# A change to a kernel

A Trainium2 kernel in Tile. Each change is traced through the code before it is run; then its result is given, and at the end why.

## The inputs

From the reference program:

~~~python
D_MODEL = 1024
BATCH = 1
SEQ = 256
DEPTH = 2
DEC_BATCH = 8
DEC_SEQ = 1
PAST_LEN = 1024
PAGE_SIZE = 128
N_A_LAYERS = DEPTH // 2
N_B_LAYERS = DEPTH - N_A_LAYERS
SSM_GROUP = 16
N_SSM_GROUPS = D_MODEL // SSM_GROUP
SSM_STATE = 64
DT_MIN = 1e-3
DT_MAX = 1e-1
DIL_WINDOWS = (128, 512, 2048)
DIL_RATES = (1, 4, 16)
N_DIL = 3
HEADS_PER_GROUP = 8
HEAD_DIM = 64
ATTN_WIDTH = HEADS_PER_GROUP * HEAD_DIM
D_FF = 2816
EPS = 1e-6
NEG = -1e30
kernel_name = 'yoco_s5_dilated_alibi_macaron'
~~~

The reference program's inputs, by name, type and shape:

~~~text
x_prompt: float32 [1, 256, 1024]
x_sample: float32 [8, 1, 1024]
state_ssm_re: float32 [1, 8, 64, 64]
state_ssm_im: float32 [1, 8, 64, 64]
cache_kv_w128: float32 [8, 128, 2, 8, 64]
cache_kv_w512: float32 [8, 512, 2, 8, 64]
cache_kv_w2048: float32 [8, 1024, 2, 8, 64]
norm_ffn1: float32 [2, 1024]
ffn1_w_in: float32 [2, 1024, 5632]
ffn1_w_out: float32 [2, 2816, 1024]
norm_mix: float32 [2, 1024]
norm_ffn2: float32 [2, 1024]
ffn2_w_in: float32 [2, 1024, 5632]
ffn2_w_out: float32 [2, 2816, 1024]
norm_kv: float32 [1024]
norm_final: float32 [1024]
ssm_log_dt: float32 [1, 64]
ssm_lambda_re: float32 [1, 64, 64]
ssm_lambda_im: float32 [1, 64, 64]
ssm_b_re: float32 [1, 64, 64, 16]
ssm_b_im: float32 [1, 64, 64, 16]
ssm_c_re: float32 [1, 64, 16, 64]
ssm_c_im: float32 [1, 64, 16, 64]
ssm_d: float32 [1, 64, 16]
glu_w: float32 [1, 1024, 2048]
glu_b: float32 [1, 2048]
attn_w_q: float32 [1, 1024, 1536]
attn_w_kv: float32 [1024, 3072]
attn_w_o: float32 [1, 512, 1024]
~~~

## The kernel

This version passes the check below. Parts that the changes do not touch are left out, as marked.

~~~python
import math
import numpy as np
import concourse.bass as bass
from concourse import mybir
F32 = mybir.dt.float32
F32R = mybir.dt.float32r
I32 = mybir.dt.int32
AF = mybir.ActivationFunctionType
ALU = mybir.AluOpType
AX = mybir.AxisListType
PSUM = bass.MemoryType.PSUM
P = 128
KC = 8
NPR = 256
NS = 8
N = NPR + NS
HC = 22
GP = 32
EPS = 1e-6
DIL = (1, 4, 16)
NCACHE = (128, 128, 64)
NKEY = (129, 129, 65)
THIRDS = ((0, 8), (8, 15), (15, 22))
KVQ = (("k", 0), ("q", 0), ("k", 1), ("v", 0), ("q", 1), ("k", 2), ("q", 2), ("v", 1),
       ("k", 3), ("q", 3), ("v", 2), ("v", 3))
PAIR_AT = ((0, 0, 1, 2, 4, 7), (0, 0, 1, 2, 4, 10), (0, 0, 1, 2, 4, 13), (0, 0, 1, 2, 5, 8))
NBLK = 4 * (2 * HC * KC + HC * KC) + 16 * KC + 12 * KC + 24 * KC + 8 * 4
def weight_plan():
    plan = []
    def ffn(which, layer):
        for a, b in THIRDS:
            for i in range(a, b):
                for c in (i, HC + i):
                    plan.append((which + "_w_in", layer, [(k, c) for k in range(KC)]))
            for o in range(KC):
                plan.append((which + "_w_out", layer, [(k, o) for k in range(a, b)]))
    ffn("ffn1", 0)
    for k in range(0, KC, 2):
        plan.append(("glu_w", 0, [(k + i, c) for i in range(2) for c in (0, 8, 1, 9)]))
    for o in range(2, KC):
        for c in (o, 8 + o):
            plan.append(("glu_w", 0, [(k, c) for k in range(KC)]))
    ffn("ffn2", 0)
    ffn("ffn1", 1)
    for kind, j in KVQ:
        for g in range(3):
            c = 4 * g + j if kind == "q" else 8 * g + (4 if kind == "v" else 0) + j
            plan.append(("attn_w_q" if kind == "q" else "attn_w_kv", 0, [(k, c) for k in range(KC)]))
    for o in range(0, KC, 2):
        plan.append(("attn_w_o", 0, [(k, o + i) for i in range(2) for k in range(4)]))
    ffn("ffn2", 1)
    return plan
class Program:
    def __init__(self, tc, I, O):
        self.tc, self.nc, self.I, self.O = tc, tc.nc, I, O
        self.plan = weight_plan()
        self.used = 0
        self.conv = []
        self.raws = []
        self.todo = []
        self.woff = 0
        self.uid = 0
        self.queue = []
    def name(self, s):
        self.uid += 1
        return f"{s}_{self.uid}"
    def T(self, pool, shape, tag, dt=F32, bufs=1):
        return pool.tile(list(shape), dt, tag=tag, name=self.name(tag), bufs=bufs)
    def bank(self, tag):
        return self.ps.tile([P, 512], F32, tag=tag, bufs=self.psb[tag], name=self.name(tag))
    def ts(self, out, a, s1, op0, s2=None, op1=None, eng=None):
        e = eng or self.nc.vector
        if op1 is None:
            e.tensor_scalar(out=out, in0=a, scalar1=s1, scalar2=None, op0=op0)
        else:
            e.tensor_scalar(out=out, in0=a, scalar1=s1, scalar2=s2, op0=op0, op1=op1)
    def stt(self, out, a, s, b, op0, op1):
        self.nc.vector.scalar_tensor_tensor(out=out, in0=a, scalar=s, in1=b, op0=op0, op1=op1)
    def tt(self, out, a, b, op, eng=None):
        (eng or self.nc.vector).tensor_tensor(out=out, in0=a, in1=b, op=op)
    def mul(self, out, a, b, eng=None):
        self.tt(out, a, b, ALU.mult, eng)
    def add(self, out, a, b, eng=None):
        self.tt(out, a, b, ALU.add, eng)
    def sub(self, out, a, b, eng=None):
        self.tt(out, a, b, ALU.subtract, eng)
    def later(self, n, fn):
        self.queue.append([n, fn])
    def tick(self):
        due = []
        for q in self.queue:
            q[0] -= 1
        due = [q for q in self.queue if q[0] < 0]
        self.queue = [q for q in self.queue if q[0] >= 0]
        for _, fn in due:
            fn()
    def load(self):
        n = len(self.raws)
        if n == len(self.plan):
            return
        m = len(self.plan[n][2])
        raw = self.T(self.wp, [P, 1024], "wraw", bufs=3)
        src = self.I["w"][self.woff * P * P:(self.woff + m) * P * P]
        self.nc.sync.dma_start(raw[:, :m * P], src.rearrange("(p f) -> p f", p=P))
        self.woff += m
        self.raws.append(raw)
    def high(self):
        n = len(self.conv)
        if n == len(self.plan):
            return
        m = len(self.plan[n][2]) * P
        hi = self.T(self.wp, [P, 1024], "whi", F32R, bufs=3)
        lo = self.T(self.wp, [P, 1024], "wlo", F32R, bufs=3)
        self.nc.scalar.copy(hi[:, :m], self.raws[n][:, :m])
        self.conv.append([(hi[:, i:i + P], lo[:, i:i + P]) for i in range(0, m, P)])
        self.todo.append((lo[:, :m], self.raws[n][:, :m], hi.bitcast(F32)[:, :m]))
    def low(self):
        for t in self.todo:
            self.sub(*t)
            self.load()
        self.todo = []
    def slab(self, name, layer, blocks):
        n = self.used
        assert self.plan[n] == (name, layer, blocks), (self.plan[n], name, layer, blocks)
        self.used += 1
        self.low()
        return self.conv[n]
    def mm3(self, out, blk, act, first, last):
        nc = self.nc
        wh, wl = blk
        ah, al = act
        nc.tensor.matmul(out, wh, ah, start=first, stop=False)
        nc.tensor.matmul(out, wh, al, start=False, stop=False)
        nc.tensor.matmul(out, wl, ah, start=False, stop=last)
    def block(self, name, layer, c, acts, k0=0, tag="mm"):
        w = self.slab(name, layer, [(k0 + k, c) for k in range(len(acts))])
        pt = self.bank(tag)
        for k, a in enumerate(acts):
            self.mm3(pt[:, :N], w[k], a, k == 0, k == len(acts) - 1)
        self.high()
        return pt
    def pair(self, specs, acts, tag="mm", between=None):
# ... lines 143 to 150 left out
        for pt, w in zip(pts, ws):
            self.mm3(pt[:, :N], w[n - 1], acts[n - 1], False, True)
        self.high()
        self.high()
        return pts
    def split(self, pool, tag, src, scale=None, mid=None):
        nc = self.nc
        hi = self.T(pool, [P, N], tag + "h", F32R)
        lo = self.T(pool, [P, N], tag + "l", F32R)
        if scale is None:
            nc.scalar.copy(hi, src)
            if mid is not None:
                mid()
            self.sub(lo, src, hi.bitcast(F32))
        else:
            nc.scalar.activation(hi, src, AF.Copy, scale=scale)
            self.stt(lo, src, scale, hi.bitcast(F32), ALU.mult, ALU.subtract)
        return hi, lo
    def square(self, c, eng=None):
        nc = self.nc
        if c == 0:
            self.ss = self.T(self.wk, [P, N], "ss")
            nc.scalar.activation(self.ss, self.h[0], AF.Square)
        else:
            sq = self.T(self.wk, [P, N], "sq")
            nc.scalar.activation(sq, self.h[c], AF.Square)
            self.add(self.ss, self.ss, sq, eng or (nc.vector if c == KC - 1 else nc.gpsimd))
    def rsqrt(self, r, ms, n):
        v = self.T(self.wk, [P, n], "t1", bufs=2)
        a = self.T(self.wk, [P, n], "t2", bufs=2)
        self.ts(v, ms, EPS, ALU.add)
        self.ts(a.bitcast(I32), v.bitcast(I32), 1, ALU.logical_shift_right)
        self.ts(r.bitcast(I32), a.bitcast(I32), -1, ALU.mult, 0x5F3759DF, ALU.add)
        for _ in range(3):
            self.mul(a, r, r)
            self.stt(a, a, -0.5, v, ALU.mult, ALU.mult)
            self.stt(r, a, 1.5, r, ALU.add, ALU.mult)
    def norm(self, tag="r", pool=None):
        pt = self.bank("aux")
        self.nc.tensor.matmul(pt[:, :N], self.ones, self.ss, start=True, stop=True)
        r = self.T(pool or self.wk, [P, N], tag)
        self.rsqrt(r, pt[:, :N], N)
        return r
    def hg(self, c, which, tag="hg"):
        g = self.gains[:, which, c:c + 1]
        return self.split(self.act, f"{tag}{c}", self.h[c], g)
    def ffn(self, which, layer, hg, post, norm, filler=iter(())):
# ... lines 198 to 200 left out
        for third, (a, b) in enumerate(THIRDS):
            hid = []
            for i in range(a, b):
                t1 = self.T(self.wk, [P, N], "t1", bufs=2) if r is not None else None
                if i == 0:
# ... lines 206 to 208 left out
                    self.mul(t1, pa[:, :N], r)
                    nc.scalar.activation(t1, t1, AF.Silu)
                    self.low()
                    next(filler, None)
                else:
                    pa = self.block(win, layer, i, hg)
                    self.mul(t1, pa[:, :N], r)
                    nc.scalar.activation(t1, t1, AF.Silu)
                    self.low()
                    next(filler, None)
                    pb = self.block(win, layer, HC + i, hg)
                t2 = self.T(self.wk, [P, N], "t2", bufs=2)
                self.mul(t2, pb[:, :N], r)
                self.mul(t2, t2, t1)
                hid.append(self.split(self.act, f"hid{i - a}", t2, mid=self.low if i < b - 1 else None))
                self.low()
                next(filler, None)
            for o in range(KC):
                if o == 0:
# ... lines 228 to 232 left out
                else:
                    pt = pts[1]
                self.stt(self.h[o], pt[:, :N], 0.5, self.h[o], ALU.mult, ALU.add)
                if third == 2:
                    post(o)
                self.low()
                next(filler, None)
    def build(self):
        tc, nc, I = self.tc, self.nc, self.I
        self.psb = {"mm": 4, "aux": 4}
        with (
            tc.tile_pool(name="const", bufs=1) as self.cp,
            tc.tile_pool(name="weights", bufs=1) as self.wp,
            tc.tile_pool(name="acts", bufs=1) as self.act,
            tc.tile_pool(name="work", bufs=1) as self.wk,
            tc.tile_pool(name="ps", bufs=1, space=PSUM) as self.ps,
            tc.manual_schedule(),
        ):
            self.gains = self.cp.tile([P, 8, KC], F32, name="gains")
            nc.scalar.dma_start(self.gains, I["gains"])
            hx = []
            for k in range(2):
                t = self.act.tile([P, KC // 2, N], F32, name=f"h{k}")
                nc.scalar.dma_start(t, I["x"][:, 4 * k:4 * k + 4])
                hx.append(t)
            self.h = [hx[c // 4][:, c % 4] for c in range(KC)]
            self.load()
            self.ones = self.cp.tile([P, P], F32, name="ones")
            nc.vector.memset(self.ones, 1.0 / 1024.0)
            self.ident = self.cp.tile([P, P], F32, name="ident")
            with tc.tile_pool(name="s5", bufs=1) as self.s5:
                self.s5_load()
                fill = self.s5_build()
                self.load()
                self.load()
                hg = []
                for c in range(KC):
                    if c in (1, 3, 5):
                        self.high()
                    hg.append(self.hg(c, 0))
                    self.low()
                for c in range(KC):
                    self.square(c, nc.vector)
                nc.sync.dma_start(self.ident, I["ident"])
                def post(o):
                    self.square(o)
                    if o in (2, 3):
                        self.s5_up(o - 2)
                self.ffn("ffn1", 0, hg, post, self.norm, fill)
                for _ in fill:
                    pass
                hg = self.s5_mixer()
            nxt, kvt = [], []
            with tc.tile_pool(name="kvp", bufs=1) as self.kv:
                def post(o):
                    self.square(o)
                    nxt.append(self.hg(o, 3))
                    g = self.gains[:, 4, o:o + 1]
                    kvt.append(self.split(self.kv, f"hkv{o}", self.h[o], g))
                def norm():
                    self.rkv = self.norm("rkv", self.kv)
                    return self.rkv
                self.ffn("ffn2", 0, hg, post, self.norm)
                hg, nxt2 = nxt, []
                def post(o):
                    self.square(o)
                    nxt2.append(self.hg(o, 5))
                self.attn_load()
                self.ffn("ffn1", 1, hg, post, norm)
                hg = self.attention(nxt2, kvt)
            hy = []
            def post(o):
                self.square(o)
                hy.append(self.T(self.act, [P, N], f"hg{o}h"))
                nc.scalar.activation(hy[o], self.h[o], AF.Copy, scale=self.gains[:, 7, o:o + 1])
            self.ffn("ffn2", 1, hg, post, self.norm)
            r = self.norm()
            for c in range(KC):
                self.mul(hy[c], hy[c], r, nc.gpsimd if c in (2, 5) else None)
                (nc.sync if c % 2 else nc.scalar).dma_start(self.O["y"][:, c], hy[c])
    def s5_load(self):
        nc, I, s5 = self.nc, self.I, self.s5
        self.prm = s5.tile([P, 3, GP], F32, name="prm")
        nc.sync.dma_start(self.prm, I["ssm"])
        self.G = [s5.tile([P, GP, 4, 32], F32, name=f"G{j}") for j in range(2)]
        self.Tm = s5.tile([P, GP, 4, 32], F32, name="Tm")
        for t in self.G:
            nc.vector.memset(t, 0.0)
        self.glub = s5.tile([P, 16], F32, name="glub")
        nc.sync.dma_start(self.glub, I["glub"])
        self.s0 = s5.tile([P, 2, GP, NS], F32, name="s0")
        nc.sync.dma_start(self.s0, I["s0"])
        self.fins = s5.tile([P, 2, GP, NS], F32, name="fins")
        self.inj = [s5.tile([P, GP, P], F32, name=f"inj{j}") for j in range(2)]
        self.rot = [s5.tile([P, GP, 64], F32, name=f"rot{j}") for j in range(2)]
        self.fin = s5.tile([P, 2, GP], F32, name="fin")
        self.ap = [s5.tile([P, GP, 5], F32, name=f"ap{j}") for j in range(2)]
        self.mag4 = s5.tile([P, GP], F32, name="mag4")
        self.ur = [None] * KC
    def fma(self, out, a, s, b, op0, op1, eng):
        self.ts(out, a, s, op0, eng=eng)
        self.tt(out, out, b, op1, eng)
    def exp(self, out, x, tmp, e):
        a, b, c = tmp[:3]
        self.ts(a, x, -87.0, ALU.max, 88.0, ALU.min, e)
        self.ts(b, a, 1.4426950408889634, ALU.mult, 12582912.0, ALU.add, e)
        self.ts(b, b, -12582912.0, ALU.add, eng=e)
        self.fma(c, b, -0.693359375, a, ALU.mult, ALU.add, e)
        self.fma(a, b, 2.12194440e-4, c, ALU.mult, ALU.add, e)
        self.ts(c, a, 1.0 / 5040, ALU.mult, eng=e)
        for k in (1.0 / 720, 1.0 / 120, 1.0 / 24, 1.0 / 6, 0.5, 1.0):
            self.fma(c, c, k, a, ALU.add, ALU.mult, e)
        self.ts(c, c, 1.0, ALU.add, eng=e)
        self.ts(a.bitcast(I32), b, 127.0, ALU.add, 8388608.0, ALU.mult, e)
        self.mul(out, c, a, e)
    def sincos(self, s, c, x, tmp, e):
        nc = self.nc
        C1, C2, C3 = 6.28125, 1.93500518798828125e-3, 3.01991598195675e-7
        for out, shift, add in ((s, 0.0, 0.0), (c, 0.25, math.pi / 2)):
            k, y, z = tmp
            self.ts(k, x, 1.0 / (2 * math.pi), ALU.mult, shift, ALU.add, e)
            self.ts(k, k, 12582912.0, ALU.add, eng=e)
            self.ts(k, k, -12582912.0, ALU.add, eng=e)
            self.fma(y, k, -C1, x, ALU.mult, ALU.add, e)
            self.fma(z, k, -C2, y, ALU.mult, ALU.add, e)
            self.fma(y, k, -C3, z, ALU.mult, ALU.add, e)
            if add:
                self.ts(y, y, add, ALU.add, eng=e)
            self.ts(y, y, -3.1415925, ALU.max, 3.1415925, ALU.min, e)
            nc.scalar.activation(out, y, AF.Sin)
    def cmul(self, o, a, b, t, eng=None):
        self.mul(t[0], a[0], b[0], eng)
        self.mul(t[1], a[1], b[1], eng)
        self.sub(o[0], t[0], t[1], eng)
        self.mul(t[0], a[0], b[1], eng)
        self.mul(t[1], a[1], b[0], eng)
        self.add(o[1], t[0], t[1], eng)
    def s5_build(self):
        nc, I, s5 = self.nc, self.I, self.s5
        pg = nc.gpsimd
        sm = lambda n: s5.tile([P, GP], F32, name=self.name(n))
        li, lr, ldt = self.prm[:, 1], self.prm[:, 0], self.prm[:, 2]
        scr = self.T(s5, [P, 16, GP], "A")
        t = [scr[:, k] for k in range(3)]
        t2 = [scr[:, k] for k in range(10, 13)]
        dt, x, am, den = (scr[:, k] for k in range(3, 7))
        cc = [scr[:, 7 + k] for k in range(2)]
        mag = sm("mag")
        u = [sm("u") for _ in range(2)]
        self.exp(dt, ldt, t, pg)
        self.mul(x, li, dt, pg)
        self.sincos(u[1], u[0], x, t2, pg)
        self.mul(x, lr, dt, pg)
        self.exp(mag, x, t, pg)
        self.mul(den, lr, lr, pg)
        self.mul(t[0], li, li, pg)
        self.add(den, den, t[0], pg)
        yield
        ap = self.ap
        for j in range(2):
            pg.memset(ap[j][:, :, 0], 1.0 - j)
            self.mul(ap[j][:, :, 1], mag, u[j], pg)
        nc.vector.reciprocal(den, den)
        for k in (2, 3, 4):
            self.cmul([ap[j][:, :, k] for j in range(2)], [ap[j][:, :, k - 1] for j in range(2)],
                      [ap[j][:, :, 1] for j in range(2)], t, pg)
        nap = s5.tile([P, GP, 5], F32, name="nap")
        self.ts(nap, ap[1], -1.0, ALU.mult, eng=pg)
        self.ts(am, ap[0][:, :, 1], -1.0, ALU.add, eng=pg)
        for o, (y0, y1, op) in enumerate(((am, ap[1][:, :, 1], ALU.add), (ap[1][:, :, 1], am, ALU.subtract))):
            self.mul(t[0], y0, lr, pg)
            self.mul(t[1], y1, li, pg)
            self.tt(t[0], t[0], t[1], op, pg)
            self.mul(cc[o], t[0], den, pg)
        yield
        qn = self.T(s5, [P, 2, 4, GP], "D0")
        qr = self.T(s5, [P, 2, 4, GP], "dec")
        self.ccs = s5.tile([P, 2, GP], F32, name="ccs")
        for j in range(2):
            nc.scalar.copy(qn[:, j, 3], cc[j])
            nc.scalar.copy(self.ccs[:, j], cc[j])
        for k in (1, 2, 3):
            self.cmul([qn[:, j, 3 - k] for j in range(2)], cc, [ap[j][:, :, k] for j in range(2)], t, pg)
        yield
        for q in range(4):
            for k in range(4):
                nc.scalar.copy(qr[32 * k:32 * k + 32, :, q], qn[32 * q:32 * q + 32, :, k])
            if q % 2:
                yield
        e = [u, [sm("e") for _ in range(2)]]
        tp = [sm("tp") for _ in range(2)]
        for k in range(2):
            self.cmul(e[1], e[0], e[0], tp, pg)
            e = e[::-1]
        rot = self.rot
        for j in range(2):
            pg.memset(rot[j][:, :, 0], 1.0 - j)
        self.mul(t[0], mag, mag, pg)
        self.mul(self.mag4, t[0], t[0], pg)
        pg.memset(self.Tm, 0.0)
        yield
        def rotation():
            e_, m = e, 1
            while m < 64:
                n = min(GP, 256 // m)
                for g in range(0, GP, n):
                    gs = slice(g, g + n)
                    big = [self.T(s5, [P, 256], f"P{j}", bufs=1) for j in range(2)]
                    eb = [e_[0][j][:, gs, None].to_broadcast([P, n, m]) for j in range(2)]
                    self.cmul([rot[j][:, gs, m:2 * m] for j in range(2)], [rot[j][:, gs, 0:m] for j in range(2)], eb,
                              [b[:, :n * m].rearrange("p (a b) -> p a b", b=m) for b in big], pg)
                if m < 32:
                    self.cmul(e_[1], e_[0], e_[0], tp, pg)
                    e_ = e_[::-1]
                m *= 2
                yield
            big = [self.T(s5, [P, GP, NS], f"P{j}", bufs=1) for j in range(2)]
            ab = [ap[j][:, :, 1, None].to_broadcast([P, GP, NS]) for j in range(2)]
            self.cmul([self.fins[:, j] for j in range(2)], [self.s0[:, j] for j in range(2)], ab, big, pg)
            yield
        rots = rotation()
        bbz2 = [[self.T(s5, [P, 4, 32], f"B{i}{j}", bufs=1) for j in range(2)] for i in range(2)]
        g02 = [[self.T(s5, [P, 4, 32], f"C{i}{j}", bufs=1) for j in range(2)] for i in range(2)]
        ni = self.T(s5, [P, 4, 4, 32], "A", bufs=1)
        dd = s5.tile([P, KC, 32], F32, name="dd")
        nc.sync.dma_start(dd, I["dd"])
        for z in (*bbz2[0], *bbz2[1], *g02[0], *g02[1], ni):
            pg.memset(z, 0.0)
        hv = ((slice(0, 64), slice(0, 16)), (slice(64, 128), slice(16, 32)))
        src = {}
        def fetch(c, *names):
            for n in names if c < KC else ():
                src[n] = self.T(s5, {"br": [P, 2, 4, 4, 16], "bc": [P, 4, 4, 16]}[n], n)
                nc.sync.dma_start(src[n], I[n][c])
        fetch(0, "br", "bc")
        def matrices(c):
            bbz, g0 = bbz2[c % 2], g02[c % 2]
            gs = slice(4 * c, 4 * c + 4)
            br, bc = src["br"], src["bc"]
            tn = [self.T(s5, [P, 4, 4, 16], f"D{k}", bufs=1) for k in range(2)]
            qb = [qr[:, j, :, gs, None].to_broadcast([P, 4, 4, 16]) for j in range(2)]
            for o, op in enumerate((ALU.subtract, ALU.add)):
                self.mul(tn[0], br[:, o], qb[0])
                self.mul(tn[1], br[:, 1 - o], qb[1])
                nv = ni.rearrange("p g b t -> p b g t")
                for k in range(2):
                    bs = slice(2 * k, 2 * k + 2)
                    self.tt(nv[:, bs, :, 16 * k:16 * k + 16], tn[0][:, bs], tn[1][:, bs], op)
                nc.vector.transpose(self.inj[o][:, gs].rearrange("p g q -> p (g q)"),
                                    ni.rearrange("p g b t -> p (g b t)"))
                yield
            fetch(c + 1, "br")
            tg = [self.T(s5, [P, 4, 4, 16], f"P{k}", bufs=1) for k in range(2)]
            cr, ci = (bc[:, k, :, None, :].to_broadcast([P, 4, 4, 16]) for k in (2, 3))
            pr, pi, npi = (z[:, gs, 1:5, None].to_broadcast([P, 4, 4, 16]) for z in (ap[0], ap[1], nap))
            for o, (y0, y1) in enumerate(((pr, pi), (npi, pr))):
                self.mul(tg[0], cr, y0, pg)
                self.mul(tg[1], ci, y1, pg)
                for ps_, cs in hv:
                    self.sub(self.G[o][ps_, gs, :, cs], tg[0][ps_], tg[1][ps_], pg)
            for ps_, cs in hv:
                nc.scalar.copy(g0[0][ps_, :, cs], bc[ps_, 2])
                nc.scalar.mul(g0[1][ps_, :, cs], bc[ps_, 3], -1.0)
            yield
            tb = [z.rearrange("p a b c -> p (a b c)")[:, :64].rearrange("p (a b) -> p a b", b=16) for z in tg]
            cb = [self.ccs[:, j, gs, None].to_broadcast([P, 4, 16]) for j in range(2)]
            for o, op in enumerate((ALU.subtract, ALU.add)):
                self.mul(tb[0], bc[:, o], cb[0], pg)
                self.mul(tb[1], bc[:, 1 - o], cb[1], pg)
                for ps_, cs in hv:
                    self.tt(bbz[o][ps_, :, cs], tb[0][ps_], tb[1][ps_], op, pg)
            fetch(c + 1, "bc")
            yield
        def lags(c):
            bbz, g0 = bbz2[c % 2], g02[c % 2]
            gs = slice(4 * c, 4 * c + 4)
            kp = self.bank("aux")
            for part in range(2):
                for o in range(2):
                    for j in range(4):
                        if part == 0:
                            out, rhs = kp[32 * j:32 * j + 32, 0:32], g0[o][:, j]
                        else:
                            out = kp[32 * j:32 * j + 32, 32:128]
                            rhs = self.G[o][:, 4 * c + j, 0:3].rearrange("p a b -> p (a b)")
                        nc.tensor.matmul(out, bbz[o][:, j], rhs, start=(o == 0), stop=(o == 1),
                                         tile_position=(0, 32 * j))
            ks = self.T(self.wk, [P, 4, 32], "sq", bufs=1)
            self.add(ks[:, 0], kp[:, 0:32], dd[:, c])
            nc.vector.tensor_copy(ks[:, 1:4], kp[:, 32:128].rearrange("p (a b) -> p a b", b=32))
            yield
            for j in range(4):
                for s in range(4):
                    nc.scalar.copy(self.Tm[32 * s:32 * s + 32, c * 4 + j, s:4], ks[32 * j:32 * j + 32, 0:4 - s])
            yield
        def spread(c):
            m = matrices(c) if c < KC else iter(())
            g = lags(c - 1) if c else iter(())
            for n in range(6):
                next(m, None)
                next(g, None)
                if n in (1, 3):
                    next(rots, None)
                yield
        for c in range(KC + 1):
            yield from spread(c)
    def s5_up(self, c):
        nc = self.nc
        h, g = self.h[c], self.gains[:, 1, c:c + 1]
        if c == 0:
            self.upk = [self.T(self.s5, [P, 4, 80], f"P{j}") for j in range(2)]
            self.selb = {}
            for t in self.upk:
                nc.gpsimd.memset(t, 0.0)
        up = self.upk[c % 2]
        self.ts(up[:, :, 8:72], h[:, :NPR].rearrange("p (m s) -> p s m", s=4), g, ALU.mult)
        self.ts(up[:, 0, 0:8], h[:, NPR:], g, ALU.mult)
        self.ts(up[:, 3, 72:80], h[:, NPR:], g, ALU.mult)
    def s5_sel(self, c, tag):
        nc, up = self.nc, self.upk[c % 2]
        pt = self.selb[c] = self.bank(tag)
        for j in range(4):
            for s in range(4):
                nc.tensor.matmul(pt[32 * s:32 * s + 32, j * 80:j * 80 + 80], self.ident[:, 32 * j:32 * j + 32],
                                 up[:, s], start=True, stop=True, tile_position=(0, 32 * s))
    def s5_scale(self, c, rr):
        u = self.ur[c] = self.T(self.act, [P, 4, 80], f"hg{c}h")
        self.mul(u, self.selb.pop(c)[:, :320].rearrange("p (a b) -> p a b", b=80),
                 rr[:, None, :].to_broadcast([P, 4, 80]))
    def s5_mixer(self):
        nc, wk, s5 = self.nc, self.wk, self.s5
        pg = nc.gpsimd
# ... lines 565 to 567 left out
        pg.memset(sp, 1.0)
        nc.vector.tensor_copy(sp[:, :, 8:72], self.ss[:, :NPR].rearrange("p (m s) -> p s m", s=4))
        for s, c0 in ((0, 0), (3, 72)):
            nc.vector.tensor_copy(sp[:, s, c0:c0 + 8], self.ss[:, NPR:])
        pt = self.bank("aux")
        for s in range(4):
# ... lines 574 to 578 left out
        rr = s5.tile([P, 80], F32, name="rr")
        self.rsqrt(rr, pt[:, :80], 80)
        self.s5_scale(0, rr)
        NB = 2
# ... lines 583 to 585 left out
        def stage_v(c):
# ... lines 587 to 594 left out
            C, S = rot[0][:, gs], rot[1][:, gs]
            tmp = [self.T(wk, [P, 4, 64], f"t{1 + k % 2}", bufs=2) for k in range(4)]
            self.mul(tmp[0], v[0][:, :, 0:64], C)
            self.mul(tmp[1], v[1][:, :, 0:64], S)
            self.add(tmp[0], tmp[0], tmp[1], pg)
            self.mul(tmp[2], v[1][:, :, 0:64], C)
            self.mul(tmp[3], v[0][:, :, 0:64], S)
            self.sub(tmp[2], tmp[2], tmp[3], pg)
            for o in range(2):
                self.add(self.fins[:, o, gs], self.fins[:, o, gs], v[o][:, :, 64:72])
            dec = self.T(s5, [P, 4, 64], "dec")
            nc.scalar.copy(dec, self.mag4[:, gs, None].to_broadcast([P, 4, 64]))
            pg.memset(dec[:, :, 0], 0.0)
            st[c] = tmp, dec
        def stage_scan(c):
            tmp, dec = st.pop(c)
            z = self.T(s5, [P, 2, 4, 64], "A")
            for o in range(2):
                nc.vector.tensor_tensor_scan(
                    out=z[:, o].rearrange("p a b -> p (a b)"), data0=dec.rearrange("p a b -> p (a b)"),
                    data1=tmp[2 * o].rearrange("p a b -> p (a b)"), initial=0.0, op0=ALU.mult, op1=ALU.add)
            st[c] = z
        def stage_x(c):
            z = st.pop(c)
            gs = slice(4 * c, 4 * c + 4)
            C, S = rot[0][:, gs], rot[1][:, gs]
            x = [self.T(s5, [P, 4, 74], f"{'DP'[c % 2]}{o}") for o in range(2)]
            for o in range(2):
                nc.scalar.copy(x[o][:, :, 0:8], self.s0[:, o, gs])
                pg.memset(x[o][:, :, 8], 0.0)
            xr, xi = (x[o][:, :, 9:73] for o in range(2))
# ... lines 626 to 631 left out
            for o in range(2):
                nc.scalar.copy(self.fin[:, o, gs], x[o][:, :, 72])
            st[c] = x
        def stage_y(c):
# ... lines 636 to 653 left out
        def stage_g(c, part=0):
            if c == 0:
                glu.extend(self.bank("mm") for _ in range(2 * NB))
            if c % 2 == 0:
                self.gw = self.slab("glu_w", 0, cols(c))
            w = self.gw[4 * (c % 2):4 * (c % 2) + 4]
            for i in range(2 * NB):
                self.mm3(glu[i][:, :N], w[i], acc[c], c == 0, c == KC - 1)
            if c % 2:
                self.high()
                self.low()
        def out(o, pv, pz):
            t1 = self.T(wk, [P, N], "t1", bufs=2)
            t2 = self.T(wk, [P, N], "t2", bufs=2)
            self.ts(t2, pz[:, :N], self.glub[:, 8 + o:9 + o], ALU.add)
            nc.scalar.activation(t2, t2, AF.Tanh, scale=0.5)
            self.ts(t1, pv[:, :N], self.glub[:, o:o + 1], ALU.add, 0.5, ALU.mult)
            self.stt(t1, t2, 1.0, t1, ALU.add, ALU.mult)
            self.add(self.h[o], self.h[o], t1)
            self.square(o)
            hg.append(self.hg(o, 2))
            self.low()
        ys = {}
        for t in range(KC + 2):
            if 1 <= t <= KC:
                stage_x(t - 1)
            if t >= 2:
                acc.append(self.split(self.act, f"hid{t - 2}", ys.pop(t - 2)))
            if t < KC:
                stage_v(t)
            if 1 <= t <= KC:
                ys[t - 1] = stage_y(t - 1)
            for c in ((1, 2, 3), (4, 5), (6, 7))[t] if t < 3 else ():
                self.s5_scale(c, rr)
# ... lines 688 to 692 left out
            if t < KC:
                stage_scan(t)
        nc.sync.dma_start(self.O["sp"], self.fin)
        nc.sync.dma_start(self.O["ss"], self.fins)
        specs = lambda o: [("glu_w", 0, o, 0), ("glu_w", 0, 8 + o, 0)]
        w7 = self.gw
        def last():
            for i in range(2 * NB):
                self.mm3(glu[i][:, :N], w7[4 + i], acc[7], False, True)
            self.high()
        p2 = self.pair(specs(2), acc, "aux", last)
        for o in range(NB):
# ... lines 705 to 709 left out
    def attn_load(self):
        nc, I, kv = self.nc, self.I, self.kv
        self.bias = kv.tile([P, 1152], F32, name="bias")
        nc.sync.dma_start(self.bias, I["bias"])
        self.sbias = kv.tile([P, 323], F32, name="sbias")
        nc.sync.dma_start(self.sbias, I["sbias"])
        self.dmask = kv.tile([P, 8, 64], F32, name="dmask")
        nc.sync.dma_start(self.dmask, I["dmask"])
        self.sel = kv.tile([P, 4], F32, name="sel")
        nc.sync.dma_start(self.sel, I["sel"])
        self.SS = [kv.tile([P, 323], F32, name=f"SS{q}") for q in range(2)]
        self.vs = kv.tile([P, 4, 3, NS], F32, name="vs")
        self.pn = kv.tile([P, 4, 3, NS], F32, name="pn")
        self.pr = kv.tile([P, 2, 3, 4], F32, name="pr")
# ... lines 724 to 727 left out
    def load_k(self, j):
        nc, kv, I = self.nc, self.kv, self.I
        for q in range(2):
            for g in range(3):
                t = self.T(kv, [P, 4, NKEY[g]], f"kc{g}", bufs=2)
                nc.sync.dma_start(t, I[f"kc{g}"][j, q])
                self.kc[j, q, g] = t
    def load_v(self, n):
        nc, kv, I = self.nc, self.kv, self.I
        q, i = divmod(n, 3)
        v = self.T(kv, [P, 4, 512], "vc", bufs=3)
        src = I[f"vc{(0, 1, 2)[i]}"][:, 4 * q:4 * q + 4]
        nc.sync.dma_start(v[:64] if i == 2 else v, src)
        self.vc.append(v)
    def kvq(self, kind, g, j, acts, t):
        nc, kv = self.nc, self.kv
        if kind == "q":
            pt = self.block("attn_w_q", 0, 4 * g + j, acts)
            x = self.T(kv, [P, N], f"q{g}", bufs=2)
            self.stt(x, pt[:, :N], 0.125, self.rq, ALU.mult, ALU.mult)
            self.low()
            t[kind, g] = x
# ... lines 750 to 754 left out
        self.low()
        nc.sync.dma_start(self.O["kv"][b], x)
        if kind == "k":
            t[kind, g] = x
            return
        nc.gpsimd.tensor_copy(self.vs[:, j, g], x[:, NPR:])
        def tokens():
            vt = self.T(kv, [P, 2, P], f"vt{g}", bufs=2)
            z = self.bank("aux")
            for k in range(2):
                nc.tensor.transpose(z[:, k * P:(k + 1) * P], x[:, k * P:(k + 1) * P], self.ident)
            nc.scalar.copy(vt, z[:, :256].rearrange("p (a b) -> p a b", b=P))
            t[kind, g] = vt
        self.later(1, tokens)
    def sample_q(self, j, t):
        nc, kv = self.nc, self.kv
        qb = t["qb"] = self.T(kv, [P, 3, NS, 32], "qb")
        nc.gpsimd.memset(qb, 0.0)
        for g in range(3):
            for k in range(2):
                ps_ = slice(64 * k, 64 * k + 64)
                nc.gpsimd.tensor_copy(qb[ps_, g, :, 2 * j + k], t["q", g][ps_, NPR:])
            for q in range(2):
                nc.gpsimd.tensor_copy(self.kc[j, q, g][:, :, 128 if g == 0 else 0],
                                      t["k", g][:, NPR + 4 * q:NPR + 4 * q + 4])
    def sample_scores(self, j, t):
        nc = self.nc
        for q in range(2):
            pt = self.bank("aux")
            for g, c0 in enumerate((0, 194, 129)):
                kc = self.kc.pop((j, q, g))
                for b in range(4):
                    nc.tensor.matmul(pt[32 * b:32 * b + 32, c0:c0 + NKEY[g]], t["qb"][:, g, 4 * q + b], kc[:, b],
                                     start=True, stop=True, tile_position=(0, 32 * b))
            self.add(self.SS[q], self.sbias if j == 0 else self.SS[q], pt[:, :323])
        if j < 3:
            self.load_k(j + 1)
    def softmax(self, *ss):
        nc, kv = self.nc, self.kv
        ms = [self.T(kv, [P, 1], "m", bufs=4) for _ in ss]
        ls = [self.T(kv, [P, 1], "l", bufs=4) for _ in ss]
        for s, m, l in zip(ss, ms, ls):
            nc.vector.tensor_reduce(out=m, in_=s, axis=AX.X, op=ALU.max, negate=True)
            nc.scalar.activation(s, s, AF.Exp, bias=m, accum_out=l)
        for s, l in zip(ss, ls):
            nc.vector.reciprocal(l, l)
            self.ts(s, s, l, ALU.mult)
    def scores(self, j, k, t):
        nc, kv = self.nc, self.kv
# ... lines 804 to 813 left out
        s0 = self.T(kv, [P, 384], "S0", bufs=2)
        self.stt(s1[:, 0:512], self.bias[:, 0:512], sl, b0[:, :512], ALU.mult, ALU.add)
        self.stt(s1[:, 512:768], self.bias[:, 512:768], sl, b1[:, :256], ALU.mult, ALU.add)
        self.stt(s0, self.bias[:, 768:1152], sl, b2[:, :384], ALU.mult, ALU.add)
        self.softmax(s1, s0)
        t["p", k] = s1, s0
    def turn(self, k, t):
        nc, kv = self.nc, self.kv
        s1, s0 = t["p", k]
        pt = self.T(kv, [P, 3, 384], "PT", bufs=3)
        for g in range(3):
            z = self.bank("aux")
            nc.tensor.transpose(z[:, 0:128], s0[:, g * P:(g + 1) * P], self.ident)
            for kk in range(2):
                nc.tensor.transpose(z[:, 128 + kk * P:256 + kk * P],
                                    s1[:, g * 256 + kk * P:g * 256 + (kk + 1) * P], self.ident)
            (nc.vector.tensor_copy if g == 1 else nc.scalar.copy)(pt[:, g], z[:, :384])
        t["pt", k] = pt
    def values(self, j, t):
# ... lines 833 to 842 left out
        hi, lo = self.mg[j]
        nc.scalar.copy(hi[:, :NPR], z[:, :NPR])
        self.sub(lo[:, :NPR], z[:, :NPR], hi.bitcast(F32)[:, :NPR])
    TILES = ((0, 128), (195, 128), (130, 64))
    NEW = (128, 194, 129)
    def sample_probs(self):
        nc = self.nc
        self.softmax(*self.SS)
        for q in range(2):
            for g, c in enumerate(self.NEW):
                self.ts(self.pr[:, q, g], self.sel, self.SS[q][:, c:c + 1], ALU.mult)
    def sample_turn(self):
        nc, kv = self.nc, self.kv
        self.spT = []
        for q in range(2):
            z = self.bank("aux")
            for i, (c0, n) in enumerate(self.TILES):
                nc.tensor.transpose(z[:n, i * P:(i + 1) * P], self.SS[q][:, c0:c0 + n], self.ident)
            pT = self.T(kv, [P, 384], "spT", bufs=2)
            nc.scalar.copy(pT[:, 0:256], z[:, 0:256])
# ... lines 863 to 872 left out
    def sample_values(self, q):
        nc, kv = self.nc, self.kv
        o = self.bank("aux")
        for i, (c0, n) in enumerate(self.TILES):
            v = self.vc[3 * q + i]
            for b in range(4):
                nc.tensor.matmul(o[32 * b:32 * b + 32, :], self.spT[q][:n, i * P + 32 * b:i * P + 32 * b + 32],
                                 v[:n, b], start=(i == 0), stop=(i == 2), tile_position=(0, 32 * b))
            if q == 0:
                self.load_v(3 + i)
        om = self.om[q] = self.T(kv, [P, 8, 64], "om", bufs=2)
        self.mul(om, o.rearrange("p (a b) -> p a b", b=64), self.dmask)
# ... lines 885 to 907 left out
        def head_pair(j, at):
            for n, fn in zip(at, (lambda: self.scores(j, 0, t[j]), lambda: self.sample_q(j, t[j]),
                                  lambda: self.sample_scores(j, t[j]),
                                  lambda: (self.turn(0, t[j]), self.scores(j, 1, t[j])),
                                  lambda: self.turn(1, t[j]), lambda: self.values(j, t[j]))):
                self.later(n, fn)
# ... lines 914 to 988 left out
def _pair(a):
    a = a.reshape((GP, 2, 64) + a.shape[2:])
    a = np.moveaxis(a, 0, 2)
    return a.reshape((P, GP) + a.shape[3:])
def _arrays(v):
    A = dict(_tables())
# ... lines 995 to 1003 left out
    bc = [_pair(v["ssm_b_re"][0]), _pair(v["ssm_b_im"][0]),
          _pair(v["ssm_c_re"][0].transpose(0, 2, 1)), _pair(v["ssm_c_im"][0].transpose(0, 2, 1))]
    A["bc"] = np.stack(bc, 1).reshape(P, 4, KC, 4, 16).transpose(2, 0, 1, 3, 4)
    br = np.stack(bc[:2], 0).reshape(2, 4, 32, KC, 4, 16).transpose(3, 2, 0, 1, 4, 5)
    A["br"] = np.tile(br, (1, 4, 1, 1, 1, 1))
# ... lines 1009 to 1022 left out
_OUT = {"y": (P, KC, N), "kv": (24, P, N), "sp": (P, 2, GP), "ss": (P, 2, GP, NS)}
def kernel(**inputs):
# ... lines 1025 to 1030 left out
    I = {k: nc.dram_tensor(f"in_{k}", a.shape, mybir.dt.from_np(a.dtype), kind="ExternalInput").ap()
         for k, a in arrays.items()}
    I["w"] = nc.dram_tensor("in_w", (NBLK * P * P,), F32, kind="ExternalInput").ap()
    O = {k: nc.dram_tensor(f"out_{k}", s, F32, kind="ExternalOutput").ap() for k, s in _OUT.items()}
# ... lines 1035 to 1051 left out
    def unpair(a):
        a = a.reshape((2, 64, GP) + a.shape[2:])
        return np.moveaxis(a, 2, 0).reshape((64, 64) + a.shape[3:])
# ... lines 1055 to 1062 left out
~~~

## The check

Each version is built for the chip and then run in the instruction-level simulator with its race detector on. The run must end, and the outputs must be finite and agree with the reference within bounds. A version can fail by a data race, a semaphore race, a deadlock, NaN or inf, wrong values, a read of memory that it has not written, or a refusal by the build. The simulator fills memory that was never written with NaN and refuses most reads of bytes that still belong to an earlier tile. Tile gives a tile its slot at its first write; tiles of one tag take their slots in the order in which the code first writes them, while other ready work may be reordered; a deadlock over slots is found when the kernel is built.

## Change 1, to the kernel above

~~~diff
--- before.py
+++ after.py
@@ -23,6 +23,7 @@
 THIRDS = ((0, 8), (8, 15), (15, 22))
 KVQ = (("k", 0), ("q", 0), ("k", 1), ("v", 0), ("q", 1), ("k", 2), ("q", 2), ("v", 1),
        ("k", 3), ("q", 3), ("v", 2), ("v", 3))
+PARAM_STEPS = 8
 PAIR_AT = ((0, 0, 1, 2, 4, 7), (0, 0, 1, 2, 4, 10), (0, 0, 1, 2, 4, 13), (0, 0, 1, 2, 5, 8))
 NBLK = 4 * (2 * HC * KC + HC * KC) + 16 * KC + 12 * KC + 24 * KC + 8 * 4
 def weight_plan():
@@ -248,6 +249,7 @@
             tc.tile_pool(name="ps", bufs=1, space=PSUM) as self.ps,
             tc.manual_schedule(),
         ):
+            nc.scalar.preload_act_table(AF.Silu)
             self.gains = self.cp.tile([P, 8, KC], F32, name="gains")
             nc.scalar.dma_start(self.gains, I["gains"])
             hx = []
@@ -256,24 +258,26 @@
                 nc.scalar.dma_start(t, I["x"][:, 4 * k:4 * k + 4])
                 hx.append(t)
             self.h = [hx[c // 4][:, c % 4] for c in range(KC)]
-            self.load()
             self.ones = self.cp.tile([P, P], F32, name="ones")
             nc.vector.memset(self.ones, 1.0 / 1024.0)
             self.ident = self.cp.tile([P, P], F32, name="ident")
             with tc.tile_pool(name="s5", bufs=1) as self.s5:
+                self.prm = self.s5.tile([P, 3, GP], F32, name="prm")
+                nc.sync.dma_start(self.prm, I["ssm"])
+                for _ in range(3):
+                    self.load()
                 self.s5_load()
+                nc.sync.dma_start(self.ident, I["ident"])
                 fill = self.s5_build()
-                self.load()
-                self.load()
+                next(fill)
                 hg = []
                 for c in range(KC):
-                    if c in (1, 3, 5):
-                        self.high()
                     hg.append(self.hg(c, 0))
                     self.low()
-                for c in range(KC):
+                    if c in (0, 2, 4):
+                        self.high()
                     self.square(c, nc.vector)
-                nc.sync.dma_start(self.ident, I["ident"])
+                next(fill)
                 def post(o):
                     self.square(o)
                     if o in (2, 3):
@@ -312,12 +316,8 @@
                 (nc.sync if c % 2 else nc.scalar).dma_start(self.O["y"][:, c], hy[c])
     def s5_load(self):
         nc, I, s5 = self.nc, self.I, self.s5
-        self.prm = s5.tile([P, 3, GP], F32, name="prm")
-        nc.sync.dma_start(self.prm, I["ssm"])
         self.G = [s5.tile([P, GP, 4, 32], F32, name=f"G{j}") for j in range(2)]
         self.Tm = s5.tile([P, GP, 4, 32], F32, name="Tm")
-        for t in self.G:
-            nc.vector.memset(t, 0.0)
         self.glub = s5.tile([P, 16], F32, name="glub")
         nc.sync.dma_start(self.glub, I["glub"])
         self.s0 = s5.tile([P, 2, GP, NS], F32, name="s0")
@@ -345,21 +345,18 @@
         self.ts(c, c, 1.0, ALU.add, eng=e)
         self.ts(a.bitcast(I32), b, 127.0, ALU.add, 8388608.0, ALU.mult, e)
         self.mul(out, c, a, e)
-    def sincos(self, s, c, x, tmp, e):
-        nc = self.nc
+    def wrap(self, y, x, shift, add, tmp, e):
         C1, C2, C3 = 6.28125, 1.93500518798828125e-3, 3.01991598195675e-7
-        for out, shift, add in ((s, 0.0, 0.0), (c, 0.25, math.pi / 2)):
-            k, y, z = tmp
-            self.ts(k, x, 1.0 / (2 * math.pi), ALU.mult, shift, ALU.add, e)
-            self.ts(k, k, 12582912.0, ALU.add, eng=e)
-            self.ts(k, k, -12582912.0, ALU.add, eng=e)
-            self.fma(y, k, -C1, x, ALU.mult, ALU.add, e)
-            self.fma(z, k, -C2, y, ALU.mult, ALU.add, e)
-            self.fma(y, k, -C3, z, ALU.mult, ALU.add, e)
-            if add:
-                self.ts(y, y, add, ALU.add, eng=e)
-            self.ts(y, y, -3.1415925, ALU.max, 3.1415925, ALU.min, e)
-            nc.scalar.activation(out, y, AF.Sin)
+        k, z = tmp
+        self.ts(k, x, 1.0 / (2 * math.pi), ALU.mult, shift, ALU.add, e)
+        self.ts(k, k, 12582912.0, ALU.add, eng=e)
+        self.ts(k, k, -12582912.0, ALU.add, eng=e)
+        self.fma(y, k, -C1, x, ALU.mult, ALU.add, e)
+        self.fma(z, k, -C2, y, ALU.mult, ALU.add, e)
+        self.fma(y, k, -C3, z, ALU.mult, ALU.add, e)
+        if add:
+            self.ts(y, y, add, ALU.add, eng=e)
+        self.ts(y, y, -3.1415925, ALU.max, 3.1415925, ALU.min, e)
     def cmul(self, o, a, b, t, eng=None):
         self.mul(t[0], a[0], b[0], eng)
         self.mul(t[1], a[1], b[1], eng)
@@ -374,51 +371,63 @@
         li, lr, ldt = self.prm[:, 1], self.prm[:, 0], self.prm[:, 2]
         scr = self.T(s5, [P, 16, GP], "A")
         t = [scr[:, k] for k in range(3)]
-        t2 = [scr[:, k] for k in range(10, 13)]
+        t2 = [scr[:, k] for k in range(10, 12)]
+        ys = [scr[:, k] for k in range(12, 14)]
         dt, x, am, den = (scr[:, k] for k in range(3, 7))
         cc = [scr[:, 7 + k] for k in range(2)]
         mag = sm("mag")
         u = [sm("u") for _ in range(2)]
+        nc.vector.memset(self.G[0], 0.0)
+        pg.memset(self.G[1], 0.0)
         self.exp(dt, ldt, t, pg)
         self.mul(x, li, dt, pg)
-        self.sincos(u[1], u[0], x, t2, pg)
-        self.mul(x, lr, dt, pg)
-        self.exp(mag, x, t, pg)
         self.mul(den, lr, lr, pg)
         self.mul(t[0], li, li, pg)
         self.add(den, den, t[0], pg)
+        self.wrap(ys[1], x, 0.0, 0.0, t2, pg)
+        self.wrap(ys[0], x, 0.25, math.pi / 2, t2, pg)
+        self.mul(x, lr, dt, pg)
+        self.exp(mag, x, t, pg)
         yield
+        nc.vector.reciprocal(den, den)
+        for j in range(2):
+            nc.scalar.activation(u[j], ys[j], AF.Sin)
         ap = self.ap
         for j in range(2):
             pg.memset(ap[j][:, :, 0], 1.0 - j)
             self.mul(ap[j][:, :, 1], mag, u[j], pg)
-        nc.vector.reciprocal(den, den)
-        for k in (2, 3, 4):
-            self.cmul([ap[j][:, :, k] for j in range(2)], [ap[j][:, :, k - 1] for j in range(2)],
-                      [ap[j][:, :, 1] for j in range(2)], t, pg)
-        nap = s5.tile([P, GP, 5], F32, name="nap")
-        self.ts(nap, ap[1], -1.0, ALU.mult, eng=pg)
         self.ts(am, ap[0][:, :, 1], -1.0, ALU.add, eng=pg)
         for o, (y0, y1, op) in enumerate(((am, ap[1][:, :, 1], ALU.add), (ap[1][:, :, 1], am, ALU.subtract))):
             self.mul(t[0], y0, lr, pg)
             self.mul(t[1], y1, li, pg)
             self.tt(t[0], t[0], t[1], op, pg)
             self.mul(cc[o], t[0], den, pg)
-        yield
+        for k in (2, 3, 4):
+            self.cmul([ap[j][:, :, k] for j in range(2)], [ap[j][:, :, k - 1] for j in range(2)],
+                      [ap[j][:, :, 1] for j in range(2)], t, pg)
         qn = self.T(s5, [P, 2, 4, GP], "D0")
+        tq = [self.T(s5, [P, 3, GP], f"P{j}") for j in range(2)]
         qr = self.T(s5, [P, 2, 4, GP], "dec")
         self.ccs = s5.tile([P, 2, GP], F32, name="ccs")
+        self.cmul([qn[:, j, 1:4] for j in range(2)], [cc[j][:, None].to_broadcast([P, 3, GP]) for j in range(2)],
+                  [ap[j][:, :, 1:4].rearrange("p g k -> p k g") for j in range(2)], tq, pg)
         for j in range(2):
-            nc.scalar.copy(qn[:, j, 3], cc[j])
-            nc.scalar.copy(self.ccs[:, j], cc[j])
-        for k in (1, 2, 3):
-            self.cmul([qn[:, j, 3 - k] for j in range(2)], cc, [ap[j][:, :, k] for j in range(2)], t, pg)
-        yield
+            pg.tensor_copy(qn[:, j, 0], cc[j])
+            pg.tensor_copy(self.ccs[:, j], cc[j])
+        nap = s5.tile([P, GP, 5], F32, name="nap")
+        self.ts(nap, ap[1], -1.0, ALU.mult, eng=pg)
+        src = {}
+        def fetch(c, *names):
+            for n in names if c < KC else ():
+                src[n] = self.T(s5, {"br": [P, 2, 4, 4, 16], "bc": [P, 4, 4, 16]}[n], n)
+                nc.sync.dma_start(src[n], I[n][c])
+        fetch(0, "br", "bc")
+        for _ in range(PARAM_STEPS):
+            yield
         for q in range(4):
             for k in range(4):
-                nc.scalar.copy(qr[32 * k:32 * k + 32, :, q], qn[32 * q:32 * q + 32, :, k])
-            if q % 2:
-                yield
+                nc.scalar.copy(qr[32 * (3 - k):32 * (3 - k) + 32, :, q], qn[32 * q:32 * q + 32, :, k])
+            yield
         e = [u, [sm("e") for _ in range(2)]]
         tp = [sm("tp") for _ in range(2)]
         for k in range(2):
@@ -430,7 +439,6 @@
         self.mul(t[0], mag, mag, pg)
         self.mul(self.mag4, t[0], t[0], pg)
         pg.memset(self.Tm, 0.0)
-        yield
         def rotation():
             e_, m = e, 1
             while m < 64:
@@ -441,11 +449,12 @@
                     eb = [e_[0][j][:, gs, None].to_broadcast([P, n, m]) for j in range(2)]
                     self.cmul([rot[j][:, gs, m:2 * m] for j in range(2)], [rot[j][:, gs, 0:m] for j in range(2)], eb,
                               [b[:, :n * m].rearrange("p (a b) -> p a b", b=m) for b in big], pg)
+                    if m > 2:
+                        yield
                 if m < 32:
                     self.cmul(e_[1], e_[0], e_[0], tp, pg)
                     e_ = e_[::-1]
                 m *= 2
-                yield
             big = [self.T(s5, [P, GP, NS], f"P{j}", bufs=1) for j in range(2)]
             ab = [ap[j][:, :, 1, None].to_broadcast([P, GP, NS]) for j in range(2)]
             self.cmul([self.fins[:, j] for j in range(2)], [self.s0[:, j] for j in range(2)], ab, big, pg)
@@ -459,12 +468,6 @@
         for z in (*bbz2[0], *bbz2[1], *g02[0], *g02[1], ni):
             pg.memset(z, 0.0)
         hv = ((slice(0, 64), slice(0, 16)), (slice(64, 128), slice(16, 32)))
-        src = {}
-        def fetch(c, *names):
-            for n in names if c < KC else ():
-                src[n] = self.T(s5, {"br": [P, 2, 4, 4, 16], "bc": [P, 4, 4, 16]}[n], n)
-                nc.sync.dma_start(src[n], I[n][c])
-        fetch(0, "br", "bc")
         def matrices(c):
             bbz, g0 = bbz2[c % 2], g02[c % 2]
             gs = slice(4 * c, 4 * c + 4)
@@ -528,14 +531,17 @@
         def spread(c):
             m = matrices(c) if c < KC else iter(())
             g = lags(c - 1) if c else iter(())
-            for n in range(6):
+            for n in range(5):
                 next(m, None)
-                next(g, None)
-                if n in (1, 3):
+                if n:
+                    next(g, None)
+                if n == 4:
                     next(rots, None)
                 yield
         for c in range(KC + 1):
             yield from spread(c)
+        for _ in rots:
+            yield
     def s5_up(self, c):
         nc = self.nc
         h, g = self.h[c], self.gains[:, 1, c:c + 1]
~~~

### Trace

**Step 1. The hunks, in order.**
- Adds constant `PARAM_STEPS = 8`.
- `nc.scalar.preload_act_table(AF.Silu)` is issued first on ScalarE.
- `build`: `prm` is created and loaded there. Three `load()` calls (tag `wraw`) precede `s5_load`, and the `ident` DMA moves up. `next(fill)` runs before and after the `c` loop; `high()` moves to after `low()` at c = 0, 2, 4; `square` joins the loop.
- `s5_load`: loses `prm` and the `G` memsets.
- `sincos` becomes `wrap`, without the Sin.
- `s5_build`: `t2` is scr 10-11 and `ys` is 12-13; G is memset here; Sin follows the first yield. `qn` (tag `D0`) is indexed by k; new `tq` uses tags `P0`, `P1`; `fetch` moves up; eight yields are added; the `qr` loop yields four times.
- `rotation`: yields per group when m > 2.
- `spread`: five steps, `lags` from n = 1, `rots` at n = 4; a drain of `rots` follows.

**Step 2. Preload.** The call names no tile and writes no tensor. The Trainium skill ("ScalarE: Activation LUTs") says the back end puts a table load before each activation that needs one, so a later `Sin` or `Copy` does not depend on this preload. Its builder signature is not printed; nothing visible contradicts the call.

**Step 3. Weights.** Do the three `wraw` slots survive? Loads 0, 1, 2 fill them. At c=0 `low()` sees an empty `todo`, then `high()` queues slab 0. At c=1 `low()` subtracts from raw 0 and only then calls `load()` for raw 3, which reuses slot 0. c=2 queues slab 1, c=3 drains it; c=4 queues slab 2, c=5 drains it. At the end `conv` has 3 entries and `raws` has 6, which matches the earlier 1/3/5 form. `whi` and `wlo` have 3 slots, and a fourth `high()` comes only inside `ffn`, after a block's matmuls. The order holds.

**Step 4. Squares.** `square(0)` writes `ss`; each later `sq` (one slot) is read by its `add` before the next is written. All eight land before the ffn norm.

**Step 5. First segment of fill.** `prm` is written by its DMA before `next(fill)`. `self.G` exists from `s5_load`, and both halves are fully memset before any `G` sub-write or `lags` read. `exp` gives dt; x = li*dt; `den` uses t[0]. `wrap` computes k, y = x - k*C1, z = y - k*C2, y = z - k*C3, with y a distinct scratch row (12 or 13), so nothing aliases. x is overwritten by `self.mul(x, lr, dt, pg)` after both wraps on the same queue, with Tile tracking the overlap. Shift 0 goes to ys[1], shift 0.25 plus pi/2 to ys[0]; `activation(u[j], ys[j], AF.Sin)` gives u[0] = cos and u[1] = sin, as before.

**Step 6. Second segment.** `den` is inverted on VectorE before `cc` multiplies by it. `ap` column 1 is written before `am` and `cc` read it. Powers 2 to 4 use t after `cc` has finished with it, and `cc` sits in rows 7 and 8. `nap` covers all five columns, since columns 0 to 4 are written by then. None of these operands is in PSUM, so the gpsimd engine may take them.

**Step 7. qn and qr.** Shapes: out `qn[:, j, 1:4]` is [P,3,32]; `cc[j][:, None]` broadcasts to [P,3,32]; `ap[:, :, 1:4]` rearranged is [P,3,32]; `tq` is [P,3,32]. So qn[k] = cc*ap^k, with k=0 from the tensor_copy. Is the order still that of `matrices`? Old: qn[k] = cc*ap^(3-k) copied to block k. New: index k goes to block 3-k, so block b holds power 3-b. Identical, k=0 included: block 3 gets cc.

**Step 8. Single-slot tags.** `scr` (16*32*4 = 2048 bytes) and `ni` (also 2048) share `A`; the last scr use, `self.mul(t[0], mag, mag, pg)` and the mag4 product, precedes the `ni` memset. `qn` in `D0` is last read in the q loop, before `matrices` writes `tn`. `qr` in `dec` lives through all of `matrices`; `dec` is next taken in `stage_v`, after the fill drain. `tq` is 384 bytes in a tag that already holds 1280.

**Step 9. spread against P tags.** `matrices` at n=0 and 1 makes inj, n=2 allocates `tg`, n=3 reads it through `tb`, n=4 is the end. `rots` takes `P0`/`P1` only at n=4, after the last `tb` read, and each `big` is used up before its yield. `lags(c-1)` runs at n=1 (bank, matmuls, `ks`) and n=2 (Tm copies) with the opposite parity of bbz and g0. `matrices` needs four steps and gets five. `fetch(c+1,"br")` follows the last `br` read, and `fetch(c+1,"bc")` follows the bbz products. The c=8 trip runs lags(7) to its end.

**Step 10. Does rotation finish?** Yields: m=1 and 2 none; m=4 one; m=8 one; m=16 has n=16, so two; m=32 has n=8, so four; fins one: nine. Spread gives nine `next(rots)`, the ninth computing fins; the drain adds no yield.

**Step 11. Could fill still run when `s5_up` takes `P0`/`P1`?** `upk` must live until the mixer, so a later `big` would break it. Yields: 1 + 8 + 4 + 45 = 58, two consumed before ffn, so 56 remain. Printed filler calls: third 0 gives 16+8 = 24, third 1 gives 14+8 = 22, third 2 gives 14 before its outputs: 60 before post(0), 62 before post(2). Even post(1), the first to write `sq` there, comes after `fill` is exhausted, so `ks` cannot be split from its Tm copies by a square. Hidden ffn lines could add calls, but that only ends it sooner. The margin is six.

**Step 12. DMAs and space.** `ident` is allocated before its DMA, and its readers come later. `src` is defined before `matrices`. `prm` has one creation left. No tag grows.

**Step 13. Forecast.** No fault was found. The riskiest new access is the reuse of `P0`/`P1` under the new yield counts, closed by 56 remaining yields against 62 filler calls before `s5_up(0)`, and by `rots` moving to `if n == 4:`. The residual risk is the preload call's acceptance by the builder. A pass is expected.

Verdict before the run: it passes the check (chance of passing: 90 in 100).

### Result

The version passed the check.

## Why change 1 passed

A near version deadlocked:

~~~text
DeadlockException: Deadlock detected!
Tile P0_153_922 (needed by I-924, InstTensorTensor from kernel.py::81) is waiting for a slot of tag 'P0' of pool 's5' (bufs=1); all of that tag's slots are held by P0_151_908.
Tile bc_164_1000 (needed by I-1001, InstDMACopy from kernel.py::423) is waiting for a slot of tag 'bc' of pool 's5' (bufs=1); all of that tag's slots are held by bc_46_314.
If the tiles on a line above must be live at the same time, raise bufs= for their tag or give some of them another tag.
  line 1041, in kernel: with tile.TileContext(nc) as tc:
~~~

From that version to this one:

~~~diff
--- before.py
+++ after.py
@@ -536,5 +536,5 @@
                 if n:
                     next(g, None)
-                if n == 2:
+                if n == 4:
                     next(rots, None)
                 yield
~~~

The most fragile place is tag `P0`/`P1` of pool `s5`, one slot each, shared by `tg` in `matrices` and `big` in `rotation`. `matrices` takes `tg` on its third `next`, n = 2, yields, and still reads it on the fourth, n = 3, through the `tb` views. The line `if n == 4:` starts `rots` only after those uses are written, so each `big` takes a slot that `tg` can release. Conversely each group's `cmul` finishes with `big` before the generator yields, so the next `tg` is safe too.

The near version had `if n == 2:`. For c = 0 it created `big` between the two uses of `tg`. The message says `P0_153_922` waits for the slot held by `P0_151_908`. By the name counter, these are likely the first `big` and `tg`. The later `tb` work stands behind the waiting `cmul` on the same gpsimd queue, so `tg` is never released. The second line fits: `bc_164_1000`, from `fetch(c + 1, "bc")`, waits for `bc_46_314`, whose last reads are the blocked bbz products. The rule comes from the message, the stated slot rule and `tc.manual_schedule()`: a slot frees only when the holder's last use is done, a tag's tiles are first written in code order, and each engine issues its instructions in the order written.

On a chip. No chip run of this version is shown, and a pass in the simulator leaves that open.

The trace in hindsight. Step 9 decided it: it placed `tg` at n = 2, the last `tb` read at n = 3 and `rots` at n = 4, which is exactly the point where the near version breaks. The recounts agree: nine rotation yields (1 + 1 + 2 + 4 + 1) against nine spread calls; 58 fill yields, two consumed, 56 left, against 60 printed filler calls before `post(0)` and 62 before `post(2)`. 

The run settles the open doubt of step 2, that the builder accepts `preload_act_table`. Step 3 leaned on the partly hidden `pair` for the fourth `high()`, and step 11 on partly hidden `ffn` lines, though extra calls there could only end the fill sooner.

To carry over. When a change moves where interleaved generators advance, check for each shared one-slot tag that no generator is resumed to take the slot between another's allocation and its last read in a later step.
